# A change to a kernel

A Trainium2 kernel in raw Bass. Each change is traced through the code before it is run; then its result is given, and at the end why.

## The inputs

From the reference program:

~~~python
D_MODEL = 1024
BATCH = 1
SEQ = 256
DEPTH = 1
HEAD_DIM_A = 64
N_HEADS_A = 8
WIDTH_A = N_HEADS_A * HEAD_DIM_A
DILATED_BRANCHES = ((128, 1), (512, 4), (2048, 16))
N_HEADS_B = 8
QK_NOPE_DIM = 64
QK_ROPE_DIM = 32
V_HEAD_DIM = 64
QK_HEAD_DIM_B = QK_NOPE_DIM + QK_ROPE_DIM
Q_LORA_RANK = 768
KV_LORA_RANK = 256
WIDTH_B = N_HEADS_B * V_HEAD_DIM
ROPE_THETA = 10000.0
MIX_WIDTH = WIDTH_A + WIDTH_B
D_FF = 4 * D_MODEL
REL_BUCKETS = 32
REL_MAX_DIST = 2048
Q_BLOCK = 128
EPS = 1e-6
IN_SPLITS = (WIDTH_A, WIDTH_A, WIDTH_A, Q_LORA_RANK, KV_LORA_RANK, QK_ROPE_DIM)
IN_WIDTH = sum(IN_SPLITS)
DEPTH_2 = 2
PLE_DIM = 256
N_HEADS = 16
HEAD_DIM = 64
ATT_DIM = N_HEADS * HEAD_DIM
NSA_KV_HEADS = 4
NSA_KV_DIM = NSA_KV_HEADS * HEAD_DIM
CMP_BLOCK = 32
CMP_STRIDE = 16
CMP_HIDDEN = 256
SEL_BLOCK = 64
SEL_TOPN = 16
WINDOW = 512
NSA_Q_BLOCK = 64
NSA_PROJ = ATT_DIM + 6 * NSA_KV_DIM + 3 * N_HEADS
MOBA_KV_HEADS = 4
MOBA_KV_DIM = MOBA_KV_HEADS * HEAD_DIM
MOBA_BLOCK = 256
def setup_inputs(seed=0):
    out = dict(first_inputs(seed))
    for name, value in second_inputs(seed + 1).items():
        if name != "x":
            out[name + "_2"] = value
    return out
def setup_inputs(seed=0):
    import zlib
    import numpy as np
    out = dict(_drawn_inputs(seed))
    spreads = {}
    factors = {'qnorm_a_g': 4.199,
     'knorm_a_g': 4.011,
     'cq_norm_g': 5.852,
     'ckv_norm_g': 3.437,
     'qnorm_b_g': 3.586,
     'knorm_b_g': 3.232,
     'ln_ple_2': 5.016,
     'a_q_norm_2': 6.274,
     'a_k_norm_2': 4.851,
     'a_ck_pos_2': 7.173,
     'kv_norm_2': 3.31,
     'k_norm_shared_2': 5.31,
     'b_q_norm_2': 5.324,
     'moe_b_group_2': 6.15,
     'moe_b_expert_2': 3.996}
    for name, (base, spread) in spreads.items():
        noise = np.random.default_rng([zlib.crc32(name.encode()), seed]).standard_normal(out[name].shape)
        drawn = base * np.exp(spread * noise) if base else spread * noise
        out[name] = jnp.asarray(drawn.astype(out[name].dtype))
    for name, factor in factors.items():
        out[name] = (out[name] * factor).astype(out[name].dtype)
    return out
~~~

## The kernel

This version passes the check below. Parts that the changes do not touch are left out, as marked.

~~~python
import math
import numpy as np
TOKENS, TILES, P = 256, 2, 128
D_MODEL, KB = 1024, 8
HEADS_A, DIM_A = 8, 64
Q_RANK, KV_RANK, NOPE, ROPE = 768, 256, 64, 32
DIM_B = NOPE + ROPE
IN_WIDTH = 3 * HEADS_A * DIM_A + Q_RANK + KV_RANK + ROPE
NSA_WIDTH = 1024 + 6 * 256 + 48
HEADS, KV_HEADS, DIM = 16, 4, 64
N_CMP, CMP_PAD = 15, 16
EXPERTS, GROUPS, PER_GROUP = 32, 4, 8
SPAN = 384
MASKED = -1e30
EPS = 1e-6
SLOTS, SLOT, PAIRS = 8, 1024, 4
UNITS, RAW, UNIT = 32, 3, 3072
SORTED, SORT_TILES, EXTRA = 512, 4, 3
BLOCKS, DEPTH = EXPERTS + EXTRA, 5
# ... lines 20 to 26 left out
TABLE_WIDTH = _at
# ... lines 28 to 34 stand in the diff
def route_table():
    t = np.zeros((P, ROUTE_WIDTH), np.float32)
    def put(name, value, rows=P):
        at, width = ROUTE[name]
        t[:rows, at:at + width] = value
# ... lines 40 to 43 left out
    below = (e[:, None] < e[None]).astype(np.float32)
    put("first", np.concatenate([below, below], 1), EXPERTS)
# ... lines 46 to 51 stand in the diff
    put("tile", 1.0 * np.arange(SORT_TILES)[None])
# ... lines 53 to 60 left out
def constant_table():
    t = np.zeros((P, TABLE_WIDTH), np.float32)
    def put(name, value, rows=P):
        at, width = TABLE[name]
        t[:rows, at:at + width] = value.reshape(rows, width)
# ... lines 66 to 79 left out
    put("spread", np.tile(np.eye(CMP_PAD, dtype=np.float32), (1, 8)), CMP_PAD)
# ... lines 81 to 92 left out
def build_program(nc, a, out):
# ... lines 94 to 97 left out
    ALU, ACT, AX = mybir.AluOpType, mybir.ActivationFunctionType, mybir.AxisListType
    ds = bass.ds
    ctx = ExitStack()
    def sb(name, shape, dt=F32):
        return ctx.enter_context(nc.sbuf_tensor(name, shape, dt))
    def sem(name):
        return ctx.enter_context(nc.semaphore(name))
    bank = ctx.enter_context(nc.psum_tensor("bank", [P, 8, 512], F32))
    region = -(-nc.sbuf_base // 32) * 32
    ring = sb("ring", [P, SLOTS * SLOT + PAIRS * 2 * SLOT])
    mix_at = -(-nc.sbuf_base // 32) * 32
    mix = sb("mix", [P, TILES, D_MODEL])
    toep = sb("toep", [P, HEADS_A, SPAN])
# ... lines 111 to 127 left out
    weight_parts = nc.alloc_sbuf_tensor_at("weight_parts", [P, PAIRS, 2, SLOT], F32R,
                                           offset=region + SLOTS * SLOT * 4)
# ... lines 130 to 133 left out
    embed_turned = junk[:, 0:512].rearrange("p (k n) -> p k n", k=2)
# ... lines 135 to 139 left out
        at, width = TABLE[name]
# ... lines 141 to 144 left out
    kb = arena[:, 6784:8320].rearrange("p (t n) -> p t n", t=TILES)
# ... lines 146 to 159 stand in the diff
    sorted_low = nc.alloc_sbuf_tensor_at("sorted_low", [P, KB, SORTED], F32R, offset=rows_at)
    acc = arena[:, KB * SORTED:KB * SORTED + SORT_TILES * D_MODEL]
# ... lines 162 to 185 left out
    probT_at = -(-nc.sbuf_base // 32) * 32
    probT = sb("probT", [P, 2, SPAN])
    neg_max = sb("neg_max", [P, 4, 2])
    total = sb("total", [P, 2, 8])
    share = sb("share", [P, 8])
    part = sb("part", [P, 8, 64])
    rope = sb("rope", [P, 8, TILES, 16])
    posf = sb("posf", [P, TILES])
    place_turned = nc.alloc_sbuf_tensor_at("place_turned", [P, SORT_TILES, TOKENS], F32R, offset=probT_at + 2048)
    rope_tmp = rows[:, 1, 0:512].rearrange("p (x h d) -> p x h d", x=4, h=8)
    rope_k = sb("rope_k", [P, TILES, ROPE])
    bias_row = mix[0:HEADS_A, 0, 0:SPAN]
    spare = toep[:, :, :].rearrange("p h n -> p (h n)")
# ... lines 199 to 210 left out
    rt = sb("rt", [P, TILES, 256])
    cw = sb("cw", [P, TILES, EXPERTS])
    routes = sb("routes", [P, ROUTE_WIDTH])
    chosen = sb("chosen", [P, TILES, EXPERTS])
    picks = sb("picks", [P, 2, TILES, EXPERTS])
    slot_of = sb("slot_of", [P, 2, TILES])
    counts = sb("counts", [EXPERTS, P])
    bounds = sb("bounds", [P, 2, EXPERTS])
    home = sb("home", [P, EXPERTS])
# ... lines 220 to 225 stand in the diff
    toep_dram = nc.dram_tensor("toep_dram", [HEADS_A * P * SPAN], F32).ap()
    x_loaded, table_loaded, small_loaded, stored = (
        sem(n) for n in ("x_loaded", "table_loaded", "small_loaded", "stored"))
# ... lines 229 to 247 left out
        sem(n) for n in ("scores_made", "biased", "maxed", "probs_made", "probs_turned", "probT_ready", "values_made",
                         "mixed"))
    OPEN = 2
    c_scores, c_scored, c_shifted, c_exped, c_probs, c_turned, cT_ready, c_values, c_taken = (
        sem(n) for n in ("c_scores", "c_scored", "c_shifted", "c_exped", "c_probs", "c_turned", "cT_ready",
                         "c_values", "c_taken"))
# ... lines 254 to 256 left out
        sem(n) for n in ("doubled", "cmp_turned", "blocks_made", "cmp_hid_made", "gelu_done"))
    cmp_out_made, cmp_rows_ready, kc_turned, kcT_ready, gates_ready = (
        sem(n) for n in ("cmp_out_made", "cmp_rows_ready", "kc_turned", "kcT_ready", "gates_ready"))
    blocks_cleared, hid_turned, hid_kept = sem("blocks_cleared"), sem("hid_turned"), sem("hid_kept")
    acc_cleared = sem("acc_cleared")
    logits_made, shifted, exped, cw_ready = (sem(n) for n in ("logits_made", "shifted", "exped", "cw_ready"))
    chosen_made, counted, counts_ready, slots_made, place_made = (
        sem(n) for n in ("chosen_made", "counted", "counts_ready", "slots_made", "place_made"))
    gathered, sorted_ready, shares_made, steps_ready, masks_ready = (
        sem(n) for n in ("gathered", "sorted_ready", "shares_made", "steps_ready", "masks_ready"))
# ... lines 267 to 272 stand in the diff
        sem(n) for n in ("ex_up", "ex_silu", "ex_hid", "ex_turned", "ex_kept", "ex_down", "ex_added"))
    acc_rounded, acc_split = sem("acc_rounded"), sem("acc_split")
    hid_made, bent, hid_scaled, hid_high, hid_ready, down_made, units_added = (
        sem(n) for n in ("hid_made", "bent", "hid_scaled", "hid_high", "hid_ready", "down_made", "units_added"))
    embed_landed, embed_made, embed_taken = (sem(n) for n in ("embed_landed", "embed_made", "embed_taken"))
# ... lines 278 to 286 left out
        at = next_place[0]
# ... lines 288 to 309 left out
        layer = len(unit_at) - 1
# ... lines 311 to 328 left out
        wide = [512] * (n_cols // 512)
# ... lines 330 to 378 left out
        counts = {}
        for engine in ("act", "dve"):
# ... lines 381 to 454 left out
    l_nsa_o = linear(a["a_w_out_2"][0], KB, D_MODEL, x_parts, h, "add")
    n_moe, t_moe = [None, None], [None, None]
    n_ple, t_ple, t_embed, l_gate = ([None, None] for _ in range(4))
    def moe_and_ple(layer):
        n_moe[layer] = norm([(h, rows, D_MODEL)])
        t_embed[layer] = turn(embed[:, layer], 2, [(embed_turned, None)])
        t_moe[layer] = turn(h, KB, [(turned_x, gains[f"ln_ffn{layer}"])])
# ... lines 462 to 480 left out
    l_moba_o = linear(a["b_w_out_2"][0], KB, D_MODEL, x_parts, h, "add")
# ... lines 482 to 488 left out
    def core(heads_here, at, gate=None, add=False):
# ... lines 490 to 513 left out
        for half in range(2):
# ... lines 515 to 544 left out
    def dve_link(dve, ins):
        dve_steps[0] += 1
        ins.then_inc(dve_step, 1)
        dve.wait_ge(dve_step, dve_steps[0])
# ... lines 549 to 561 left out
        for i, (src, dest, _, r) in enumerate(n["parts"]):
# ... lines 563 to 633 left out
    def wait_turned(eng, jobs):
        for engine, s in (("act", act_turned), ("dve", dve_turned)):
            n = max((j["counts"].get(engine, 0) for j in jobs), default=0)
            if n:
                eng.wait_ge(s, n)
# ... lines 639 to 645 left out
                        pe.wait_ge(took_sem(before["engine"]), before["took"])
# ... lines 647 to 670 left out
    def split_first(eng, jobs, engine, lo=0, hi=PAIRS):
        first = jobs[0]["splits"][0]
        for number in range(first + lo, min(first + hi, jobs[0]["end"] + 1)):
            split(eng, number, engine)
    def take_linear(eng, jobs, engine):
        for group in zip(jobs[0::2], jobs[1::2]):
            for number in group[0]["splits"]:
                if number + PAIRS <= group[0]["end"]:
                    split(eng, number + PAIRS, engine)
            for j in group:
                if j["engine"] != engine:
                    continue
                eng.wait_ge(lin_made, j["made"])
                if j["rooted"]:
                    eng.wait_ge(rooted, j["rooted"])
                src = bank[:, j["m"] % 4, 0:j["width"]]
                if j["kind"] == "add":
                    nc.vector.tensor_tensor(j["dest"], j["dest"], src, ALU.add).then_inc(dve_took, 1)
                elif j["kind"] == "gate":
                    nc.scalar.activation(j["dest"], src, ACT.Sigmoid, scale=j["scale"]).then_inc(act_took, 1)
                elif j["rooted"] and engine == "act":
                    nc.scalar.activation(j["dest"], src, ACT.Copy, scale=j["scale"]).then_inc(act_took, 1)
                elif j["rooted"]:
                    nc.vector.tensor_scalar(j["dest"], src, j["scale"], None, ALU.mult).then_inc(dve_took, 1)
                elif engine == "act":
                    nc.scalar.copy(j["dest"], src).then_inc(act_took, 1)
                else:
                    nc.vector.tensor_copy(j["dest"], src).then_inc(dve_took, 1)
    def wait_took(eng, jobs):
        for engine in ("act", "dve"):
# ... lines 701 to 733 left out
        first, here = s["first"], s["heads"]
# ... lines 735 to 773 left out
        first, count = s["first"], len(s["heads"])
# ... lines 775 to 811 left out
        def link(ins):
            n_links[0] += 1
            ins.then_inc(mix_step, 1)
            dve.wait_ge(mix_step, n_links[0])
# ... lines 816 to 820 left out
                link(nc.vector.tensor_tensor(share4, share4, gates[:, :, c["at"]:c["at"] + 4, c["gate"]], ALU.mult))
# ... lines 822 to 829 left out
        first, here = s["first"], s["heads"]
# ... lines 831 to 924 left out
        for at in range(RAW):
# ... lines 926 to 943 left out
        slot = b % DEPTH
        return up_landed[slot], 32 * (layer * (BLOCKS // DEPTH) + b // DEPTH + 1)
    def low_at(layer, b):
        slot = b % DEPTH
# ... lines 948 to 951 left out
        first = BLOCKS * layer
# ... lines 953 to 1034 left out
    def dve_units(dve):
# ... lines 1036 to 1059 left out
        for t in range(TILES):
            for half in range(2):
                cols = h[:, t, half * 512:(half + 1) * 512]
                nc.vector.scalar_tensor_tensor(out=cols, in0=bank[:, 2 * t + half, :], scalar=scale[:, t:t + 1],
                                               in1=cols, op0=ALU.mult, op1=ALU.add).then_inc(units_added, 1)
    def wait_units_added(eng, s):
        eng.wait_ge(units_added, 4 * (s + 1))
    def pool_clear_acc(pool, layer):
        wait_took(pool, l_nsa_o if layer == 0 else l_moba_o)
        nc.gpsimd.memset(acc, 0.0).then_inc(acc_zeroed, 1)
    def by_chunk(x, t):
        return x[:, t, :].rearrange("p (c k) -> p k c", k=KB)
    high_rows = x_high[:, :, :].rearrange("p k n -> p (k n)").rearrange("p (t n) -> p t n", t=TILES)
    low_rows = x_low[:, :, :].rearrange("p k n -> p (k n)").rearrange("p (t n) -> p t n", t=TILES)
# ... lines 1074 to 1079 left out
    def dve_split_rows(dve, layer):
        r = n_moe[layer]["parts"][0][3]
        for t in range(TILES):
            dve.wait_ge(x_high_made, TILES * layer + t + 1)
            nc.vector.scalar_tensor_tensor(out=low_rows[:, t, :], in0=h[:, t, :], scalar=r["scale"][:, t:t + 1],
                                           in1=high_rows[:, t, :], op0=ALU.mult, op1=ALU.subtract).then_inc(x_split, 1)
    def table_of(name, n=P):
        at, width = ROUTE[name]
        return routes[0:n, at:at + width]
    def pe_route(pe, layer):
        for j in t_moe[layer]:
            wait_turned(pe, [j])
            for k in range(j["j"], j["j"] + 2):
                for t in range(TILES):
# ... lines 1094 to 1115 stand in the diff
            mm = nc.tensor.matmul(bank[0:EXPERTS, 1, 0:2], chosen[:, t, :], table_of("ones")[:, 0:2], start=t == 0,
                                  stop=t == 1)
        mm.then_inc(counted, 1)
        nc.tensor.matmul(bank[:, 2, 0:64], table_of("before"), chosen[:, :, :].rearrange("p t e -> p (t e)"), start=True,
                         stop=False, skip_group_check=True)
        nc.tensor.matmul(bank[:, 2, 32:64], table_of("ones"), chosen[:, 0, :], start=False, stop=False,
                         skip_group_check=True)
# ... lines 1123 to 1155 stand in the diff
                                         place[:, t, q * P:(q + 1) * P].bitcast(F32), ident)
        mm.then_inc(place_flipped, 1)
# ... lines 1158 to 1169 stand in the diff
        return w.rearrange("p (q k n) -> p q k n", q=2, k=KB)[:, :, 4 * j:4 * j + 4, :]
    def act_cast_expert(act, layer, b):
        act.wait_ge(*up_at(layer, b))
        if b >= 2:
            act.wait_ge(ex_up, BLOCKS * layer + b - 1)
        for j in range(2):
            nc.scalar.copy(half_of(expert_high[:, b % 2, :], j),
                           half_of(expert_w[:, b % DEPTH, 0:2048], j)).then_inc(ex_cast, 1)
    def dve_split_expert(dve, layer, b, halves=(0, 1)):
        for j in halves:
            dve.wait_ge(ex_cast, 2 * (BLOCKS * layer + b) + j + 1)
            nc.vector.tensor_tensor(half_of(expert_low[:, b % DEPTH, 0:2048], j),
# ... lines 1182 to 1190 stand in the diff
        tiles = []
        def copy_x(b):
            if b < EXPERTS and b % 8 == 0:
# ... lines 1194 to 1204 stand in the diff
                           bank[:, half, :]).then_inc(place_kept, 1)
# ... lines 1206 to 1211 stand in the diff
            if b:
# ... lines 1213 to 1217 left out
        for q in range(1, SORT_TILES):
            if q == 1:
                act.wait_ge(ex_added, first + BLOCKS)
            nc.scalar.copy(acc_high[:, q, :], acc[:, q * D_MODEL:(q + 1) * D_MODEL]).then_inc(acc_rounded, 1)
    def pe_experts(pe, layer):
        first = BLOCKS * layer
        def gate_up(b):
            pe.wait_ge(ex_copied, first + b + 1)
            pe.wait_ge(ex_copied_low, first + b + 1)
            if b >= 2:
                pe.wait_ge(ex_hid, first + b - 1)
            high, low = (w.rearrange("p (q k n) -> p k q n", q=2, k=KB)
                         for w in (expert_high[:, b % 2, :], expert_low[:, b % DEPTH, 0:2048]))
# ... lines 1231 to 1236 left out
                                          stop=k == KB - 1 and n == 2)
# ... lines 1238 to 1243 stand in the diff
        def low(b):
# ... lines 1245 to 1253 left out
        for b in range(BLOCKS + 2):
            if b < BLOCKS:
                gate_up(b)
# ... lines 1257 to 1263 stand in the diff
    def pe_combine(pe, layer):
        pe.wait_ge(ex_added, BLOCKS * (layer + 1))
# ... lines 1266 to 1269 left out
        for q in range(1, SORT_TILES):
            pe.wait_ge(acc_split, (SORT_TILES - 1) * layer + q)
# ... lines 1272 to 1278 left out
    def dve_experts(dve, layer):
        v = nc.vector
        first = BLOCKS * layer
        def hid(b):
            dve.wait_ge(ex_silu, first + b + 1)
            if b >= 2:
                dve.wait_ge(ex_turned, first + b - 1)
# ... lines 1286 to 1292 stand in the diff
            else:
                at = (b - EXPERTS + 1) * D_MODEL
# ... lines 1295 to 1298 left out
                dve.wait_ge(ex_added, first + b)
# ... lines 1300 to 1307 stand in the diff
            if b >= 3:
# ... lines 1309 to 1313 left out
        for q in range(1, SORT_TILES):
            dve.wait_ge(acc_rounded, (SORT_TILES - 1) * layer + q)
            v.tensor_tensor(acc_low[:, q, :], acc[:, q * D_MODEL:(q + 1) * D_MODEL], acc_high[:, q, :],
                            ALU.subtract).then_inc(acc_split, 1)
        dve.wait_ge(down_made, OPEN + UNITS + layer + 1)
        for t in range(TILES):
            for half in range(2):
# ... lines 1321 to 1367 stand in the diff
            dve_link(dve, ins)
        def c1(at):
            return rt[:, :, at]
        def wide(x, n):
            return x.unsqueeze(2).to_broadcast([P, TILES, n])
# ... lines 1373 to 1392 left out
        link(v.scalar_tensor_tensor(out=second_best, in0=picks[:, 0], scalar=2 * MASKED, in1=allowed, op0=ALU.mult,
                                    op1=ALU.add))
        link(v.tensor_reduce(c1(56), second_best, AX.X, ALU.max))
        first_best(second_best, c1(56), EXPERTS, table_of("rank"), picks[:, 1])
        v.tensor_tensor(chosen[:, :, :], picks[:, 0], picks[:, 1], ALU.add).then_inc(chosen_made, 1)
# ... lines 1398 to 1404 stand in the diff
                             bank[:, 2, 0:64].rearrange("p (t e) -> p t e", t=TILES).unsqueeze(1).to_broadcast(
                                 [P, 2, TILES, EXPERTS]), ALU.mult))
        link(v.tensor_reduce(slot_of[:, :, :], product, AX.X, ALU.add))
        for t in range(TILES):
            last = v.tensor_scalar(place[:, t, :], table_of("place"), slot_of[:, 0, t:t + 1], None, ALU.is_equal)
        link(last)
        for t in range(TILES):
            last = v.scalar_tensor_tensor(out=place[:, t, :], in0=table_of("place"), scalar=slot_of[:, 1, t:t + 1],
# ... lines 1413 to 1446 stand in the diff
        pe_experts(pe, layer)
# ... lines 1448 to 1452 left out
    def act_moe_and_ple(act, layer):
        take_turn(act, t_embed[layer], "act")
        take_turn(act, t_moe[layer], "act")
# ... lines 1456 to 1465 stand in the diff
        take_turn(act, t_ple[layer], "act")
# ... lines 1467 to 1471 left out
    def dve_moe_and_ple(dve, layer):
# ... lines 1473 to 1483 left out
        dve.wait_ge(embed_taken, 4 * (layer + 1))
        for g in range(2):
            take_linear(dve, l_gate[layer][2 * g:2 * g + 2], "dve")
            cols = slice(g * 512, (g + 1) * 512)
            for t in range(TILES):
                wait_took(dve, l_gate[layer][2 * g + t:2 * g + t + 1])
                nc.vector.tensor_tensor(ple_tmp[:, t, cols], ple_gate[:, t, cols], ple_y[:, t, cols],
                                        ALU.mult).then_inc(gated, 1)
                dve.wait_ge(gated, 4 * layer + 2 * g + t + 1)
                nc.vector.tensor_tensor(h[:, t, cols], h[:, t, cols], ple_tmp[:, t, cols], ALU.add).then_inc(ple_done, 1)
# ... lines 1494 to 1497 left out
        for wait in c["waits"]:
            sp.wait_ge(*wait)
        sp.dma_start(c["view"], c["src"]).then_inc(c["landed"][0], 16)
    def sp_embed(sp, layer):
        sp.wait_ge(mixed, (att_m["first"] if layer == 0 else n_heads[0]) // 4)
        sp.dma_start(embed_w, a["ple_w_proj_2"][layer].rearrange("(p k) n -> p k n", k=2)).then_inc(embed_landed, 16)
    @block.sync
    def _(sp):
# ... lines 1506 to 1525 left out
    def _(pool):
        steps = [0]
        def link(ins):
            steps[0] += 1
            ins.then_inc(pool_step, 1)
            pool.wait_ge(pool_step, steps[0])
        g = nc.gpsimd
        cleared_keys = [0]
        def clear_keys(keys):
            for x in range(2):
# ... lines 1536 to 1538 left out
# ... lines 1539 to 1544 stand in the diff
        pool.wait_ge(bias_row_ready, 1)
        pool.dma_start(toep_dram.rearrange("(h p n) -> h p n", h=HEADS_A, p=P),
                       bias_row[:, :].unsqueeze(1).to_broadcast([HEADS_A, P, SPAN])).then_inc(toep_spread, 16)
# ... lines 1548 to 1593 left out
# ... lines 1594 to 1605 stand in the diff
# ... lines 1606 to 1728 left out
    def _(act):
# ... lines 1730 to 1806 left out
        for i in range(2):
            act.wait_ge(hid_turned, i + 1)
            nc.scalar.copy(cmp_hid[:, i].rearrange("p c n -> p (c n)"), bank[:, 2 * i + 1, 0:128]).then_inc(hid_kept, 1)
# ... lines 1810 to 1814 left out
        split_first(act, l_nsa_o, "act", 0, 1)
# ... lines 1816 to 1821 stand in the diff
# ... lines 1822 to 1846 left out
        split_first(act, l_moba_o, "act", 0, 1)
# ... lines 1848 to 1853 stand in the diff
    @block.vector
    def _(dve):
        v = nc.vector
        def link(ins):
            dve_link(dve, ins)
# ... lines 1859 to 1893 left out
        link(v.scalar_tensor_tensor(out=rope[:, 3], in0=rope[:, 4], scalar=-1.0, in1=rope[:, 4], op0=ALU.mult,
                                    op1=ALU.max))
# ... lines 1896 to 1968 left out
        v.tensor_reduce(r_kc["sum"], cmp_sq[:, :, :], AX.X, ALU.add).then_inc(sums_ready, 1)
# ... lines 1970 to 1987 left out
# ... lines 1988 to 1994 stand in the diff
# ... lines 1995 to 2019 left out
# ... lines 2020 to 2026 stand in the diff
# ... lines 2027 to 2051 left out
~~~

## The check

Each version is built for the chip and then run in the instruction-level simulator with its race detector on. The run must end, and the outputs must be finite and agree with the reference within bounds. A version can fail by a data race, a semaphore race, a deadlock, NaN or inf, wrong values, a read of memory that it has not written, or a refusal by the build. The simulator fills memory that was never written with NaN and refuses most reads of bytes that still belong to an earlier tile.

## Change 1, to the kernel above

~~~diff
--- before.py
+++ after.py
@@ -28,7 +28,7 @@
 ROUTE = {}
 _at = 0
 for _name, _width in (("place", SORTED), ("before", 128), ("ones", 128), ("first", 64), ("bounds", 64), ("expert", 32),
-                      ("rank", 32), ("edge", EXTRA), ("extra", EXTRA), ("slot", SORT_TILES), ("tile", SORT_TILES)):
+                      ("rank", 32), ("pack", 32), ("below", EXTRA), ("next", SORT_TILES), ("edge", EXTRA), ("extra", EXTRA), ("slot", SORT_TILES), ("tile", SORT_TILES)):
     ROUTE[_name] = (_at, _width)
     _at += _width
 ROUTE_WIDTH = _at
@@ -46,6 +46,9 @@
     put("bounds", np.concatenate([below, e[:, None] <= e[None]], 1), EXPERTS)
     put("expert", e[None])
     put("rank", EXPERTS - e[None])
+    put("pack", 4.0 ** (e % 8)[None])
+    put("below", 128.0 * np.arange(1, EXTRA + 1)[None] - 1)
+    put("next", q + 1 + 128.0 * np.arange(SORT_TILES)[None])
     put("edge", 128.0 * np.arange(1, EXTRA + 1)[None])
     put("extra", 1.0 * np.arange(1, EXTRA + 1)[None])
     put("slot", q + 128.0 * np.arange(SORT_TILES)[None])
@@ -146,14 +149,14 @@
     kvb = second[:, :].rearrange("p (t n) -> p t n", t=TILES)
     moba_q = arena[:, 0:2048].rearrange("p (t n) -> p t n", t=TILES)
     moba_kv = arena[:, 2048:3072].rearrange("p (t n) -> p t n", t=TILES)
-    ple_y = toep[:, :, :].rearrange("p h n -> p (h n)")[:, 1024:3072].rearrange("p (t n) -> p t n", t=TILES)
+    ple_y = nc.alloc_sbuf_tensor_at("ple_y", [P, TILES, 5 * D_MODEL], F32, offset=mix_at - 4 * D_MODEL)[:, :, 0:D_MODEL]
     embed_w = arena[:, 0:2048].rearrange("p (k n) -> p k n", k=2)
     ple_gate = arena[:, 2048:4096].rearrange("p (t n) -> p t n", t=TILES)
     ple_tmp = arena[:, 4096:6144].rearrange("p (t n) -> p t n", t=TILES)
     expert_w = nc.alloc_sbuf_tensor_at("expert_w", [P, DEPTH, UNIT], F32, offset=region)
     place = nc.alloc_sbuf_tensor_at("place", [P, TILES, SORTED], F32R, offset=work_at)
     expert_low = nc.alloc_sbuf_tensor_at("expert_low", [P, DEPTH, UNIT], F32R, offset=region)
-    expert_high = nc.alloc_sbuf_tensor_at("expert_high", [P, 2, 2048], F32R, offset=region + DEPTH * UNIT * 4)
+    expert_high = nc.alloc_sbuf_tensor_at("expert_high", [P, 2, 2048], F32R, offset=mix_at)
     block_high = nc.alloc_sbuf_tensor_at("block_high", [P, 2, KB, P], F32R, offset=x_high_at)
     block_low = nc.alloc_sbuf_tensor_at("block_low", [P, 2, KB, P], F32R, offset=work_at + 4096)
     sorted_high = nc.alloc_sbuf_tensor_at("sorted_high", [P, KB, SORTED], F32R, offset=arena_at)
@@ -220,6 +223,11 @@
     steps_i = sb("steps_i", [P, EXPERTS + EXTRA], mybir.dt.int32)
     home_w = sb("home_w", [P, EXPERTS])
     extra_w = sb("extra_w", [P, EXTRA])
+    shares = sb("shares", [P, SORT_TILES, EXPERTS])
+    reached, packed, words = sb("reached", [P, SORT_TILES + 1, EXPERTS]), sb("packed", [P, EXPERTS]), sb("words", [P, 4])
+    beyond, extras = (sb(n, [P, EXTRA, EXPERTS])[:, :, :] for n in ("beyond", "extras"))
+    step_links = [0]
+    mask_a, mask_b = (part[:, 4 * i:4 * i + 4, 0:32] for i in range(2))
     strays = sb("strays", [P, EXTRA])
     scratch = probT[:, :, :].rearrange("p a n -> p (a n)")
     silus, hids, hidTs = (junk[:, 256 * i:256 * i + 256].rearrange("p (b n) -> p b n", b=2) for i in range(3))
@@ -267,6 +275,8 @@
     place_flipped, place_kept, acc_zeroed = sem("place_flipped"), sem("place_kept"), sem("acc_zeroed")
     up_landed = [sem(f"up_landed{i}") for i in range(DEPTH)]
     low_landed = [sem(f"low_landed{i}") for i in range(DEPTH)]
+    step_link = sem("step_link")
+    bounds_kept, shares_kept = sem("bounds_kept"), sem("shares_kept")
     sorted_split, ex_cast, ex_split = sem("sorted_split"), sem("ex_cast"), sem("ex_split")
     ex_copied, ex_copied_low = sem("ex_copied"), sem("ex_copied_low")
     ex_up, ex_silu, ex_hid, ex_turned, ex_kept, ex_down, ex_added = (
@@ -1094,22 +1104,23 @@
                     mm = nc.tensor.matmul(bank[:, t, 0:36], turned_x[:, k, t * P:(t + 1) * P],
                                           route_w[:, layer, k, :], start=k == 0, stop=k == KB - 1)
         mm.then_inc(logits_made, 1)
-    def pe_embed(pe, layer):
-        wait_turned(pe, t_embed[layer])
-        pe.wait_ge(embed_landed, 16 * (layer + 1))
-        wait_turned(pe, t_moe[layer])
-        for t in range(TILES):
-            for half in range(2):
-                for k in range(2):
-                    mm = nc.tensor.matmul(bank[:, 4 + 2 * t + half, :], embed_turned[:, k, t * P:(t + 1) * P],
-                                          embed_w[:, k, half * 512:(half + 1) * 512], start=k == 0, stop=k == 1)
-                mm.then_inc(embed_made, 1)
-    def act_embed(act, layer):
-        for t in range(TILES):
-            for half in range(2):
-                act.wait_ge(embed_made, 4 * layer + 2 * t + half + 1)
-                nc.scalar.copy(ple_y[:, t, half * 512:(half + 1) * 512], bank[:, 4 + 2 * t + half, :]).then_inc(
-                    embed_taken, 1)
+    EMBED_BANKS = ((4, 5), (0, 3))
+    SORT_BANKS = (4, 5, 6, 7, 0, 1, 3, 2)
+    def pe_embed(pe, layer, t):
+        if t == 0:
+            wait_turned(pe, t_embed[layer])
+            pe.wait_ge(embed_landed, 16 * (layer + 1))
+            wait_turned(pe, t_moe[layer])
+        for half in range(2):
+            for k in range(2):
+                mm = nc.tensor.matmul(bank[:, EMBED_BANKS[t][half], :], embed_turned[:, k, t * P:(t + 1) * P],
+                                      embed_w[:, k, half * 512:(half + 1) * 512], start=k == 0, stop=k == 1)
+            mm.then_inc(embed_made, 1)
+    def act_embed(act, layer, t):
+        for half in range(2):
+            act.wait_ge(embed_made, 4 * layer + 2 * t + half + 1)
+            nc.scalar.copy(ple_y[:, t, half * 512:(half + 1) * 512], bank[:, EMBED_BANKS[t][half], :]).then_inc(
+                embed_taken, 1)
     def pe_places(pe, layer):
         pe.wait_ge(chosen_made, layer + 1)
         for t in range(TILES):
@@ -1123,33 +1134,36 @@
         pe.wait_ge(counts_ready, layer + 1)
         nc.tensor.matmul(bank[:, 2, 0:64], counts[:, :], table_of("first", EXPERTS), start=False, stop=True,
                          skip_group_check=True)
-        nc.tensor.matmul(bank[:, 2, 64:128], counts[:, :], table_of("bounds", EXPERTS), start=True, stop=True,
+        nc.tensor.matmul(bank[:, 1, 64:128], counts[:, :], table_of("bounds", EXPERTS), start=True, stop=True,
                          skip_group_check=True).then_inc(slots_made, 1)
     def pe_gather(pe, layer):
         pe.wait_ge(x_high_made, TILES * (layer + 1))
         pe.wait_ge(place_made, layer + 1)
         for half in range(2):
+            if half:
+                pe.wait_ge(embed_taken, 4 * (layer + 1))
+                pe.wait_ge(bounds_kept, layer + 1)
             for k in range(4 * half, 4 * half + 4):
-                if half:
-                    pe.wait_ge(sorted_split, KB * layer + k - 3)
                 for t in range(TILES):
-                    nc.tensor.matmul(bank[:, k % 4 + 4, :], by_chunk(high_rows, t)[:, k, :], place[:, t, :],
+                    nc.tensor.matmul(bank[:, SORT_BANKS[k], :], by_chunk(high_rows, t)[:, k, :], place[:, t, :],
                                      start=t == 0, stop=False)
             pe.wait_ge(x_split, TILES * (layer + 1))
             for k in range(4 * half, 4 * half + 4):
                 for t in range(TILES):
-                    mm = nc.tensor.matmul(bank[:, k % 4 + 4, :], by_chunk(low_rows, t)[:, k, :], place[:, t, :],
+                    mm = nc.tensor.matmul(bank[:, SORT_BANKS[k], :], by_chunk(low_rows, t)[:, k, :], place[:, t, :],
                                           start=False, stop=t == 1)
                 mm.then_inc(gathered, 1)
     def pe_shares(pe, layer):
         pe.wait_ge(cw_ready, layer + 1)
+        pe.wait_ge(sorted_split, KB * layer + 3)
         for q in range(SORT_TILES):
             for t in range(TILES):
-                mm = nc.tensor.matmul(bank[:, 3, q * EXPERTS:(q + 1) * EXPERTS],
+                mm = nc.tensor.matmul(bank[:, 6, q * EXPERTS:(q + 1) * EXPERTS],
                                       place[:, t, q * P:(q + 1) * P].bitcast(F32), cw[:, t, :], start=t == 0,
                                       stop=t == 1)
         mm.then_inc(shares_made, 1)
     def pe_flip_places(pe, layer):
+        pe.wait_ge(sorted_split, KB * layer + 6)
         for q in range(SORT_TILES):
             for t in range(TILES):
                 mm = nc.tensor.transpose(bank[:, q // 2, (q % 2) * 256 + t * P:(q % 2) * 256 + (t + 1) * P],
@@ -1158,12 +1172,12 @@
     def act_sort(act, layer):
         for k in range(KB):
             act.wait_ge(gathered, KB * layer + k + 1)
-            nc.scalar.activation(sorted_high[:, k, :], bank[:, 4 + k % 4, :], ACT.Copy,
+            nc.scalar.activation(sorted_high[:, k, :], bank[:, SORT_BANKS[k], :], ACT.Copy,
                                  scale=gains[f"ln_ffn{layer}"][:, k:k + 1]).then_inc(sorted_ready, 1)
     def dve_sort(dve, layer):
         for k in range(KB):
             dve.wait_ge(sorted_ready, KB * layer + k + 1)
-            nc.vector.scalar_tensor_tensor(out=sorted_low[:, k, :], in0=bank[:, 4 + k % 4, :],
+            nc.vector.scalar_tensor_tensor(out=sorted_low[:, k, :], in0=bank[:, SORT_BANKS[k], :],
                                            scalar=gains[f"ln_ffn{layer}"][:, k:k + 1], in1=sorted_high[:, k, :],
                                            op0=ALU.mult, op1=ALU.subtract).then_inc(sorted_split, 1)
     def half_of(w, j):
@@ -1182,9 +1196,8 @@
                                     half_of(expert_w[:, b % DEPTH, 0:2048], j),
                                     half_of(expert_high[:, b % 2, :], j), ALU.subtract).then_inc(ex_split, 1)
     def tiles_of(eng, b):
-        _, tiles = nc.values_load_multi_w_load_instructions(steps_i[0:1, b:b + 8], engines=[eng.engine], min_val=0,
-                                                            max_val=SORT_TILES - 1)
-        return tiles
+        packed = eng.value_load(steps_i[0:1, b // 8:b // 8 + 1], min_val=0, max_val=4 ** 8 - 1)
+        return [(packed >> 2 * j) & 3 for j in range(8)]
     def act_experts(act, layer):
         first = BLOCKS * layer
         act.wait_ge(steps_ready, layer + 1)
@@ -1194,11 +1207,13 @@
                 tiles.extend(tiles_of(act, b))
             at = tiles[b] * P if b < EXPERTS else (b - EXPERTS + 1) * P
             nc.scalar.copy(block_high[:, b % 2], sorted_high[:, :, ds(at, P)]).then_inc(ex_copied, 1)
-            nc.scalar.copy(block_low[:, b % 2], sorted_low[:, :, ds(at, P)]).then_inc(ex_copied_low, 1)
+            if b >= 2:
+                nc.scalar.copy(block_low[:, b % 2], sorted_low[:, :, ds(at, P)]).then_inc(ex_copied_low, 1)
         act.wait_ge(sorted_ready, KB * (layer + 1))
-        act.wait_ge(sorted_split, KB * (layer + 1))
         copy_x(0)
         copy_x(1)
+        act.wait_ge(shares_made, layer + 1)
+        nc.scalar.copy(shares[:, :, :].rearrange("p q e -> p (q e)"), bank[:, 6, 0:128]).then_inc(shares_kept, 1)
         act.wait_ge(place_flipped, layer + 1)
         for half in range(2):
             nc.scalar.copy(place_turned[:, 2 * half:2 * half + 2, :].rearrange("p q n -> p (q n)"),
@@ -1206,6 +1221,7 @@
         def keep(b):
             act.wait_ge(ex_turned, first + b + 1)
             nc.scalar.copy(hidTs[:, b % 2, :], bank[:, 6 + b % 2, 0:P]).then_inc(ex_kept, 1)
+        act.wait_ge(sorted_split, KB * (layer + 1))
         for b in range(BLOCKS):
             act.wait_ge(ex_up, first + b + 1)
             nc.scalar.activation(silus[:, b % 2, :], bank[:, 4 + b % 2, 0:P], ACT.Silu).then_inc(ex_silu, 1)
@@ -1238,6 +1254,8 @@
             mm.then_inc(ex_up, 1)
         def turn_hid(b):
             pe.wait_ge(ex_hid, first + b + 1)
+            if b == 0:
+                pe.wait_ge(shares_kept, layer + 1)
             if b >= 2:
                 pe.wait_ge(ex_kept, first + b - 1)
             nc.tensor.transpose(bank[:, 6 + b % 2, 0:P], hids[:, b % 2, :], ident).then_inc(ex_turned, 1)
@@ -1257,7 +1275,6 @@
             if 1 <= b <= BLOCKS:
                 turn_hid(b - 1)
             if b == 2:
-                pe.wait_ge(masks_ready, layer + 1)
                 pe.wait_ge(place_kept, 2 * (layer + 1))
             if b >= 2:
                 low(b - 2)
@@ -1286,7 +1303,7 @@
             v.tensor_tensor(hids[:, b % 2, :], silus[:, b % 2, :], bank[:, 4 + b % 2, P:2 * P], ALU.mult).then_inc(ex_hid, 1)
         def add(b):
             if b < EXPERTS:
-                if b % 8 == 0:
+                if b and b % 8 == 0:
                     tiles.extend(tiles_of(dve, b))
                 at = tiles[b] * D_MODEL
                 share_of = home_w[:, b:b + 1]
@@ -1300,8 +1317,12 @@
             v.scalar_tensor_tensor(out=here, in0=bank[:, 2 * (b % 2):2 * (b % 2) + 2, :].rearrange("p b n -> p (b n)"),
                                    scalar=share_of, in1=here, op0=ALU.mult, op1=ALU.add).then_inc(ex_added, 1)
         tiles = []
-        dve_split_expert(dve, layer, 1)
-        dve_masks(dve, layer)
+        dve.wait_ge(steps_ready, layer + 1)
+        tiles.extend(tiles_of(dve, 0))
+        dve.wait_ge(sorted_split, KB * (layer + 1))
+        for b in range(2):
+            v.tensor_copy(block_low[:, b % 2], sorted_low[:, :, ds(tiles[b] * P, P)]).then_inc(ex_copied_low, 1)
+        dve.wait_ge(masks_ready, layer + 1)
         dve.wait_ge(acc_zeroed, layer + 1)
         for b in range(BLOCKS):
             hid(b)
@@ -1321,47 +1342,62 @@
                 cols = h[:, t, half * 512:(half + 1) * 512]
                 v.tensor_tensor(cols, cols, bank[:, 2 * t + half, :], ALU.add).then_inc(units_added, 1)
     def act_route(act, layer):
+        act.wait_ge(shifted, layer + 1)
+        nc.scalar.activation(rt[:, :, 168:173], rt[:, :, 160:165], ACT.Exp).then_inc(exped, 1)
         act.wait_ge(counted, layer + 1)
         nc.scalar.copy(counts[:, :], bank[0:EXPERTS, 1, 0:1].to_broadcast([EXPERTS, P])).then_inc(counts_ready, 1)
-        act.wait_ge(shifted, layer + 1)
-        nc.scalar.activation(rt[:, :, 168:173], rt[:, :, 160:165], ACT.Exp).then_inc(exped, 1)
+        act.wait_ge(slots_made, layer + 1)
+        nc.scalar.copy(bounds[:, :, :].rearrange("p a e -> p (a e)"), bank[:, 1, 64:128]).then_inc(bounds_kept, 1)
         nc.scalar.preload_act_table(ACT.Silu)
-    def dve_masks(dve, layer):
-        v = nc.vector
+    def pool_steps(pool, layer):
+        g = nc.gpsimd
         def link(ins):
-            dve_link(dve, ins)
-        def c1(at):
-            return rt[:, :, at]
-        def wide(x, n):
-            return x.unsqueeze(2).to_broadcast([P, TILES, n])
+            ins.then_inc(step_link, 1)
+            step_links[0] += 1
+            pool.wait_ge(step_link, step_links[0])
         def over(x, n):
             return x.unsqueeze(1).to_broadcast([P, n, EXPERTS])
         def along(name, n):
             return table_of(name).unsqueeze(2).to_broadcast([P, n, EXPERTS])
         starts, ends = bounds[:, 0, :], bounds[:, 1, :]
-        dve.wait_ge(exped, layer + 1)
-        link(v.tensor_reduce(c1(37), rt[:, :, 168:172], AX.X, ALU.add))
-        link(v.scalar_tensor_tensor(out=c1(38), in0=c1(172), scalar=1.0, in1=c1(37), op0=ALU.add, op1=ALU.mult))
-        link(v.reciprocal(c1(57), c1(38)))
-        link(v.tensor_tensor(c1(58), c1(57), c1(172), ALU.mult))
-        by_first, by_second = rt[:, :, 176:208], rt[:, :, 208:240]
-        v.tensor_tensor(by_first, picks[:, 0], wide(c1(57), EXPERTS), ALU.mult)
-        link(v.tensor_tensor(by_second, picks[:, 1], wide(c1(58), EXPERTS), ALU.mult))
-        v.tensor_tensor(cw[:, :, :], by_first, by_second, ALU.add).then_inc(cw_ready, 1)
-        in0, in1 = (scratch[:, 256 + i * 128:384 + i * 128].rearrange("p (q e) -> p q e", q=SORT_TILES) for i in (0, 1))
-        v.tensor_tensor(in0, over(starts, SORT_TILES), along("slot", SORT_TILES), ALU.is_le)
-        link(v.tensor_tensor(in1, over(ends, SORT_TILES), along("slot", SORT_TILES), ALU.is_gt))
-        link(v.tensor_tensor(in0, in0, in1, ALU.mult))
-        dve.wait_ge(shares_made, layer + 1)
-        link(v.tensor_tensor(in0, in0, bank[:, 3, 0:128].rearrange("p (q e) -> p q e", q=SORT_TILES), ALU.mult))
-        link(v.tensor_tensor(in1, over(home[:, :], SORT_TILES), along("tile", SORT_TILES), ALU.is_equal))
-        link(v.tensor_tensor(in1, in1, in0, ALU.mult))
-        link(v.tensor_reduce(home_w[:, :], in1.rearrange("p q e -> p e q"), AX.X, ALU.add))
-        in1 = scratch[:, 0:96].rearrange("p (x e) -> p x e", x=EXTRA)
-        link(v.tensor_tensor(in1, over(home[:, :], EXTRA), along("extra", EXTRA), ALU.is_lt))
-        link(v.tensor_tensor(in1, in1, in0[:, 1:SORT_TILES, :], ALU.mult))
-        v.tensor_reduce(extra_w[:, :], in1, AX.X, ALU.add).then_inc(masks_ready, 1)
-        dve.wait_ge(masks_ready, layer + 1)
+        pool.wait_ge(bounds_kept, layer + 1)
+        def positive(x):
+            link(g.tensor_scalar(x, x, 0.0, 1.0, ALU.max, ALU.min))
+        def fold(x, total, n):
+            while n > 2:
+                n //= 2
+                link(g.tensor_tensor(x[:, :, 0:n], x[:, :, 0:n], x[:, :, n:2 * n], ALU.add))
+            return g.tensor_tensor(total, x[:, :, 0], x[:, :, 1], ALU.add)
+        passed = reached[:, 1:SORT_TILES]
+        g.tensor_tensor(passed, over(starts, EXTRA), along("below", EXTRA), ALU.subtract)
+        link(g.tensor_tensor(beyond, over(ends, EXTRA), along("edge", EXTRA), ALU.subtract))
+        positive(passed)
+        positive(beyond)
+        link(g.tensor_tensor(home[:, :], passed[:, 0], passed[:, 1], ALU.add))
+        link(g.tensor_tensor(home[:, :], home[:, :], passed[:, 2], ALU.add))
+        link(g.tensor_tensor(packed[:, :], home[:, :], table_of("pack"), ALU.mult))
+        link(fold(packed[:, :].rearrange("p (w j) -> p w j", w=4), words[:, 0:4], 8))
+        g.tensor_copy(steps_i[:, 0:4], words[:, 0:4])
+        link(g.tensor_tensor(extras, beyond, passed, ALU.mult))
+        link(g.tensor_tensor(extras, beyond, extras, ALU.subtract))
+        link(g.tensor_tensor(extras, extras, over(table_of("expert"), EXTRA), ALU.mult))
+        link(fold(extras, strays[:, :], EXPERTS))
+        g.tensor_copy(steps_i[:, EXPERTS:EXPERTS + EXTRA], strays[:, :]).then_inc(steps_ready, 1)
+        g.tensor_tensor(mask_a, along("next", SORT_TILES), over(starts, SORT_TILES), ALU.subtract)
+        link(g.tensor_tensor(mask_b, over(ends, SORT_TILES), along("slot", SORT_TILES), ALU.subtract))
+        positive(mask_a)
+        positive(mask_b)
+        link(g.tensor_tensor(mask_a, mask_a, mask_b, ALU.mult))
+        link(g.tensor_tensor(mask_b, reached[:, 0:SORT_TILES], reached[:, 1:SORT_TILES + 1], ALU.subtract))
+        pool.wait_ge(shares_kept, layer + 1)
+        link(g.tensor_tensor(mask_a, mask_a, shares[:, :, :], ALU.mult))
+        link(g.tensor_tensor(mask_b, mask_b, mask_a, ALU.mult))
+        link(g.tensor_tensor(extras, mask_a[:, 1:SORT_TILES], passed, ALU.mult))
+        link(g.tensor_tensor(extras, mask_a[:, 1:SORT_TILES], extras, ALU.subtract))
+        link(g.tensor_tensor(mask_b[:, 0:2], mask_b[:, 0:2], mask_b[:, 2:4], ALU.add))
+        g.tensor_tensor(home_w[:, :], mask_b[:, 0], mask_b[:, 1], ALU.add)
+        fold(extras, extra_w[:, :], EXPERTS).then_inc(masks_ready, 1)
+        pool.wait_ge(masks_ready, layer + 1)
     def dve_route(dve, layer):
         v = nc.vector
         def link(ins):
@@ -1398,7 +1434,15 @@
         link(v.tensor_tensor(rt[:, :, 160:164], groups, wide(c1(36), 4), ALU.subtract))
         v.tensor_tensor(c1(164), c1(56), c1(46), ALU.subtract).then_inc(shifted, 1)
         dve.wait_ge(chosen_made, layer + 1)
-        dve_split_expert(dve, layer, 0, (0,))
+        dve.wait_ge(exped, layer + 1)
+        link(v.tensor_reduce(c1(37), rt[:, :, 168:172], AX.X, ALU.add))
+        link(v.scalar_tensor_tensor(out=c1(38), in0=c1(172), scalar=1.0, in1=c1(37), op0=ALU.add, op1=ALU.mult))
+        link(v.reciprocal(c1(57), c1(38)))
+        link(v.tensor_tensor(c1(58), c1(57), c1(172), ALU.mult))
+        by_first, by_second = rt[:, :, 176:208], rt[:, :, 208:240]
+        v.tensor_tensor(by_first, picks[:, 0], wide(c1(57), EXPERTS), ALU.mult)
+        link(v.tensor_tensor(by_second, picks[:, 1], wide(c1(58), EXPERTS), ALU.mult))
+        v.tensor_tensor(cw[:, :, :], by_first, by_second, ALU.add).then_inc(cw_ready, 1)
         dve.wait_ge(slots_made, layer + 1)
         product = scratch[:, 0:128].rearrange("p (a t e) -> p a t e", a=2, t=TILES)
         link(v.tensor_tensor(product, picks[:, :, :, :],
@@ -1413,34 +1457,16 @@
                                           in1=place[:, t, :], op0=ALU.is_equal, op1=ALU.add)
         last.then_inc(place_made, 1)
         dve_split_rows(dve, layer)
-        link(v.tensor_copy(bounds[:, :, :].rearrange("p a e -> p (a e)"), bank[:, 2, 64:128]))
-        starts, ends = bounds[:, 0, :], bounds[:, 1, :]
-        link(v.tensor_scalar(home[:, :], starts, 128.0, None, ALU.is_ge))
-        for edge in (256.0, 384.0):
-            link(v.scalar_tensor_tensor(out=home[:, :], in0=starts, scalar=edge, in1=home[:, :], op0=ALU.is_ge,
-                                        op1=ALU.add))
-        link(v.tensor_copy(steps_i[:, 0:EXPERTS], home[:, :]))
-        def over(x, n):
-            return x.unsqueeze(1).to_broadcast([P, n, EXPERTS])
-        def along(name, n):
-            return table_of(name).unsqueeze(2).to_broadcast([P, n, EXPERTS])
-        in0, in1 = (scratch[:, i * 128:i * 128 + 96].rearrange("p (x e) -> p x e", x=EXTRA) for i in (0, 1))
-        v.tensor_tensor(in0, over(starts, EXTRA), along("edge", EXTRA), ALU.is_lt)
-        link(v.tensor_tensor(in1, over(ends, EXTRA), along("edge", EXTRA), ALU.is_gt))
-        link(v.tensor_tensor(in0, in0, in1, ALU.mult))
-        link(v.tensor_tensor(in0, in0, over(table_of("expert"), EXTRA), ALU.mult))
-        link(v.tensor_reduce(strays[:, :], in0, AX.X, ALU.add))
-        v.tensor_copy(steps_i[:, EXPERTS:EXPERTS + EXTRA], strays[:, :]).then_inc(steps_ready, 1)
-        dve_split_expert(dve, layer, 0, (1,))
         dve_sort(dve, layer)
     def pe_moe_and_ple(pe, layer):
         pe_turn(pe, t_embed[layer])
         wait_took(pe, l_nsa_o if layer == 0 else l_moba_o)
         pe_turn(pe, t_moe[layer])
         pe_route(pe, layer)
-        pe_embed(pe, layer)
+        pe_embed(pe, layer, 0)
         pe_places(pe, layer)
-        pe.wait_ge(embed_taken, 4 * (layer + 1))
+        pe_embed(pe, layer, 1)
+        pe.wait_ge(embed_taken, 4 * layer + 2)
         pe_gather(pe, layer)
         pe_shares(pe, layer)
         pe_flip_places(pe, layer)
@@ -1456,10 +1482,9 @@
         act_norm(act, n_moe[layer])
         nc.scalar.preload_act_table(ACT.Exp)
         act_split_rows(act, layer)
-        act_cast_expert(act, layer, 0)
-        act_embed(act, layer)
+        act_embed(act, layer, 0)
         act_route(act, layer)
-        act_cast_expert(act, layer, 1)
+        act_embed(act, layer, 1)
         act_sort(act, layer)
         act_experts(act, layer)
         split_first(act, l_gate[layer], "act", 0, 2)
@@ -1539,6 +1564,8 @@
                 pool.wait_ge(keys_cleared, cleared_keys[0])
         g.memset(zeros[:, :], 0.0)
         g.memset(kcT[:, :, :], 0.0)
+        g.memset(reached[:, 0:1, :], 1.0)
+        g.memset(reached[:, SORT_TILES:SORT_TILES + 1, :], 0.0)
         g.memset(eps[:, :], EPS).then_inc(cleared, 1)
         for dest, src in small:
             pool.dma_start(dest, src, allow_slow_non_contiguous=True).then_inc(small_loaded, 16)
@@ -1594,12 +1621,14 @@
         scale_heads(g, nks, scales(r_nk, 0, 4), pool_scaled)
         scale_heads(g, nkw, scales(r_nk, 4, 4), pool_scaled)
         pool_clear_acc(pool, 0)
+        pool_steps(pool, 0)
         pool.wait_ge(scale_ready, 6)
         scale_heads(g, mk, scales(r_mk, 0, 4), pool_scaled)
         pool.wait_ge(pool_scaled, 5)
         pool.wait_ge(lin_made, l_q[-1]["made"])
         clear_keys(mkT)
         pool_clear_acc(pool, 1)
+        pool_steps(pool, 1)
     @block.tensor
     def _(pe):
         pe.sem_inc(down_made, OPEN)
@@ -1816,6 +1845,8 @@
         take_turn(act, t_mix2, "act")
         split_first(act, l_nsa_o, "act", 1)
         take_linear(act, l_nsa_o, "act")
+        act_cast_expert(act, 0, 0)
+        act_cast_expert(act, 0, 1)
         nc.scalar.preload_act_table(ACT.Sqrt)
         wait_took(act, l_nsa_o)
         act_moe_and_ple(act, 0)
@@ -1848,6 +1879,8 @@
         take_turn(act, t_mix3, "act")
         split_first(act, l_moba_o, "act", 1)
         take_linear(act, l_moba_o, "act")
+        act_cast_expert(act, 1, 0)
+        act_cast_expert(act, 1, 1)
         nc.scalar.preload_act_table(ACT.Sqrt)
         wait_took(act, l_moba_o)
         act_moe_and_ple(act, 1)
@@ -1988,7 +2021,10 @@
         split_first(dve, l_nsa_o, "dve", 0, 1)
         take_turn(dve, t_mix2, "dve")
         split_first(dve, l_nsa_o, "dve", 1)
-        take_linear(dve, l_nsa_o, "dve")
+        take_linear(dve, l_nsa_o[0:2], "dve")
+        dve_split_expert(dve, 0, 0)
+        dve_split_expert(dve, 0, 1)
+        take_linear(dve, l_nsa_o[2:], "dve")
         wait_took(dve, l_nsa_o)
         dve_moe_and_ple(dve, 0)
         split_first(dve, l_kv, "dve", 0, 2)
@@ -2020,7 +2056,10 @@
         split_first(dve, l_moba_o, "dve", 0, 1)
         take_turn(dve, t_mix3, "dve")
         split_first(dve, l_moba_o, "dve", 1)
-        take_linear(dve, l_moba_o, "dve")
+        take_linear(dve, l_moba_o[0:2], "dve")
+        dve_split_expert(dve, 1, 0)
+        dve_split_expert(dve, 1, 1)
+        take_linear(dve, l_moba_o[2:], "dve")
         wait_took(dve, l_moba_o)
         dve_moe_and_ple(dve, 1)
     ctx.close()
~~~

### Trace

1. Hunks in order.
- ROUTE gains `pack` (32), `below` (3) and `next` (4), and `route_table` fills them.
- `ple_y` moves to `mix_at - 4096` with row stride 5*D_MODEL. `expert_high` moves to `mix_at`.
- New SBUF: `shares`, `reached`, `packed`, `words`, `beyond`, `extras`. `mask_a/b` are views of `part`. New semaphores: `step_link`, `bounds_kept`, `shares_kept`.
- Embed uses banks 4,5 then 0,3. Bounds go to bank 1, gather uses `SORT_BANKS`, shares use bank 6, and the flip waits on `sorted_split`.
- `tiles_of` loads one packed word. ACT makes `block_low` only for b>=2, DVE for b=0,1. ACT keeps shares in SBUF.
- The PE wait on `shares_kept` is added and its wait on `masks_ready` removed.
- `dve_masks` is replaced by `pool_steps`. The `cw` work moves into `dve_route`.
- Casts and splits of experts 0 and 1 move next to the output linears. Pool memsets the two ends of `reached`.

2. Is the new table arithmetic right? `passed = starts - (128i-1)`, clamped to 0..1, is 1 exactly when starts >= 128i. `beyond` is 1 when ends > 128i. `home` sums three passed rows. Packing by 4^(e%8) reaches at most 3*21845 = 65535, exact in fp32, and `max_val=4 ** 8 - 1` matches. `fold` with n=8 adds 4+4, then 2+2, then the final pair; n=32 works the same way. Expert 0 takes bits 0-1 of word 0, and expert 31 takes bits 14-15 of word 3.

3. Are the masks right? `next - starts` = slot+1-start is at least 1 when start <= slot, and `ends - slot` is positive when the slot is inside. `reached[q]-reached[q+1]` selects q = home, given `reached[0]=1` and `reached[4]=0`, both memset. For the extras, mask*(1-passed) equals the old `is_lt` product. All operands are SBUF, so the rule that GpSimd cannot touch PSUM is kept: bounds and shares arrive through ACT copies.

4. PSUM banks.
- Bounds in bank 1 use start=True after `counts_ready`, so the counts were already read. Gather half 1 writes banks 0,1,3,2 after all of `embed_taken`, after `bounds_kept`, and after `place_made` (DVE is finished with bank 2).
- Shares in bank 6 follow `sorted_split` +3, and k=2 is `SORT_BANKS[2]`=6.
- The flip writes banks 0 and 1 (k=4,5) after +6.
- `turn_hid(0)` into bank 6 waits for `shares_kept`.
- `low(0)` waits for `place_kept`.
- `gate_up` into banks 4,5 follows DVE's block copies, which come after all the splits. The banks close.

5. Is there a wait cycle? ACT waits for `steps_ready`. Pool gives it after `bounds_kept`, which ACT issued earlier. Pool then waits for `shares_kept`; ACT issues that after `shares_made`, which needs `cw_ready` and `sorted_split` +3. DVE delivers both before it waits for `masks_ready`. No cycle shows. The loads behind the early casts are gated in left-out lines.

6. Who increments `ex_copied_low`? Before the change it was ACT alone. Now DVE runs `for b in range(2): v.tensor_copy(block_low[:, b % 2], ...).then_inc(ex_copied_low, 1)`, and ACT increments it from `copy_x(b)` for b >= 2. PE waits by value: `pe.wait_ge(ex_copied_low, first + b + 1)`. For layer 0 (first = 0):
- `gate_up(0)` needs 1, met by DVE's first copy, and then gives `ex_up` = 1.
- `gate_up(1)` needs 2, meant to be DVE's second copy.
- ACT passes `act.wait_ge(ex_up, first + b + 1)` at b=0 on value 1. That proves only DVE's first copy.

ACT primes `copy_x(0)` and `copy_x(1)`, so a two-buffer loop refills with block b+2 once `ex_up` b has passed. The exact refill line is left out, but the priming of two points to `copy_x(2)` at b=0. No printed wait puts DVE's second increment before that one.

7. Could an earlier ACT wait order it? Before the loop ACT waits on `shares_made`, `place_flipped` and `sorted_split` = 8. DVE makes its copies after the last of these, so none covers them. `keep(0)` waits on `ex_turned`, which needs DVE's `hid(0)` after the copies, but it sits under `if b:` and is not run at b=0. So the count can become 2 from DVE's first and ACT's block 2, and PE starts `gate_up(1)` with block 1's low part unproven. The same holds at first = 35 for layer 1.

8. Does the new `ple_y` survive until its read? The ring is 16384 floats. `expert_w` takes 0..15359. `ple_y[:,0]` takes 15360..16383. `expert_high` takes 16 KiB from `mix_at`, and `ple_y[:,1]` takes the next 4 KiB, toep floats 2048..3071. These do not collide with each other. But `weight_parts` [P,4,2,1024] starts at ring float 8192, so pair 3, part 1 is floats 15360..16383: exactly `ple_y[:,0]`. The gate linear runs after the experts, with `split_first(act, l_gate[layer], "act", 0, 2)` and `split(eng, number + PAIRS, engine)`. With 1024 columns and eight k-blocks it would fill every pair. Only afterwards does DVE read `ple_y[:, t, cols]`. The body of `split` and the gate's definition are left out, but the shapes point to tile 0 being overwritten by weight parts. The old `ple_y` lay wholly in toep, clear of the ring.

9. Remaining places. `mask_a/b` in `part` are touched after `bounds_kept`, past the attention work. `place` (4 KiB at `work_at`) ends where `block_low` begins. Splitting `l_nsa_o` into `[0:2]` and `[2:]` keeps the pairs whole. The early cast overwrites mix after its turns were taken; later users of toep floats below 2048 are not printed.

10. Weighing. Two faults stand. The mixed increments on `ex_copied_low` are met first, in the first layer's expert loop, on any schedule where the detector compares order rather than luck. The overwritten `ple_y[:,0]` comes later, at the gate; it would show as a race on those bytes. The forecast is a semaphore race at PE's wait for block 1, with wrong values as the runner-up.

Verdict before the run: it fails with a semaphore race (chance of passing: 10 in 100).

### Result

The version failed with a data race.

~~~text
RaceCondition: Single-core race (core 0)
WRITE(place_turned_66) without proper synchronization with prior op WRITE(part) which is Pool instruction #134, but this WRITE is only synchronized with Pool instructions through #129.
Prior Instruction I-1002 :  PL TensorTensor wait:S[step_link]>=20 out=[dt.float32@part_set:[[512, 128], [64, 4], [1, 32]]] in=[dt.float32@part_set:[[512, 128], [64, 4], [1, 32]], dt.float32@part_set+256:[[512, 128], [64, 4], [1, 32]]] op=AluOpType.mult  update:S[step_link]++1
Current Instruction I-8119 : ACT TensorCopy wait:S[place_flipped]>=1 out=[dt.float32r@place_turned_66_set:[[1024, 128], [1, 512]]] in=[dt.float32@bank_set:[[4096, 128], [1, 512]]]  update:S[place_kept]++1
~~~

## Trying a fix

Pool #134 is the product written to `mask_a`, in `part`; ACT's `place_turned` copy knows Pool only through #129. `probT` ends at byte 3072, `neg_max`, `total` and `share` end at 3200, and `part` runs to 5248. `place_turned` covers 2048 to 6144 from the same base, hence all of `part`. ACT waits for `place_flipped`, never for Pool's masks. The line placing `mask_a` and `mask_b` in `part` set it off. They need bytes free until `masks_ready`. `scratch[:, 256:512]` ends at byte 2048 and held the old masks; this placement needs no ACT wait or new space. Two more printed slips are mended: ACT's third increment of `ex_copied_low` must follow DVE's two, and tile 0 of `ple_y` must leave `weight_parts` before the gate likely overwrites it.

~~~diff
--- before.py
+++ after.py
@@ -150,5 +150,6 @@
     moba_q = arena[:, 0:2048].rearrange("p (t n) -> p t n", t=TILES)
     moba_kv = arena[:, 2048:3072].rearrange("p (t n) -> p t n", t=TILES)
-    ple_y = nc.alloc_sbuf_tensor_at("ple_y", [P, TILES, 5 * D_MODEL], F32, offset=mix_at - 4 * D_MODEL)[:, :, 0:D_MODEL]
+    ple_y = toep[:, :, :].rearrange("p h n -> p (h n)")[:, 1024:3072].rearrange("p (t n) -> p t n", t=TILES)
+    ple_first = nc.alloc_sbuf_tensor_at("ple_first", [P, D_MODEL], F32, offset=mix_at - 4 * D_MODEL)
     embed_w = arena[:, 0:2048].rearrange("p (k n) -> p k n", k=2)
     ple_gate = arena[:, 2048:4096].rearrange("p (t n) -> p t n", t=TILES)
@@ -228,7 +229,8 @@
     beyond, extras = (sb(n, [P, EXTRA, EXPERTS])[:, :, :] for n in ("beyond", "extras"))
     step_links = [0]
-    mask_a, mask_b = (part[:, 4 * i:4 * i + 4, 0:32] for i in range(2))
     strays = sb("strays", [P, EXTRA])
     scratch = probT[:, :, :].rearrange("p a n -> p (a n)")
+    mask_a, mask_b = (scratch[:, 256 + i * 128:384 + i * 128].rearrange("p (q e) -> p q e", q=SORT_TILES)
+                      for i in range(2))
     silus, hids, hidTs = (junk[:, 256 * i:256 * i + 256].rearrange("p (b n) -> p b n", b=2) for i in range(3))
     toep_dram = nc.dram_tensor("toep_dram", [HEADS_A * P * SPAN], F32).ap()
@@ -1120,6 +1122,7 @@
         for half in range(2):
             act.wait_ge(embed_made, 4 * layer + 2 * t + half + 1)
-            nc.scalar.copy(ple_y[:, t, half * 512:(half + 1) * 512], bank[:, EMBED_BANKS[t][half], :]).then_inc(
-                embed_taken, 1)
+            cols = slice(half * 512, (half + 1) * 512)
+            dest = ple_y[:, t, cols] if t else ple_first[:, cols]
+            nc.scalar.copy(dest, bank[:, EMBED_BANKS[t][half], :]).then_inc(embed_taken, 1)
     def pe_places(pe, layer):
         pe.wait_ge(chosen_made, layer + 1)
@@ -1209,4 +1212,6 @@
             nc.scalar.copy(block_high[:, b % 2], sorted_high[:, :, ds(at, P)]).then_inc(ex_copied, 1)
             if b >= 2:
+                if b == 2:
+                    act.wait_ge(ex_copied_low, first + 2)
                 nc.scalar.copy(block_low[:, b % 2], sorted_low[:, :, ds(at, P)]).then_inc(ex_copied_low, 1)
         act.wait_ge(sorted_ready, KB * (layer + 1))
@@ -1235,4 +1240,5 @@
             if q == 1:
                 act.wait_ge(ex_added, first + BLOCKS)
+                nc.scalar.copy(ple_y[:, 0, :], ple_first[:, :])
             nc.scalar.copy(acc_high[:, q, :], acc[:, q * D_MODEL:(q + 1) * D_MODEL]).then_inc(acc_rounded, 1)
     def pe_experts(pe, layer):
~~~

The masks end where `place_turned` begins, and DVE's `product` uses only floats 0 to 127. The new ACT wait counts DVE copies that depend on no later ACT work. Tile 0 moves to its old place after `ex_added` shows `expert_high` free, and later `acc_rounded` increments order DVE behind it. No SBUF total grows. The risks are left-out users of `scratch`, of the ring tail or of `toep`, and another race around the early casts. Chance of passing: 69 in 100.

The patched version passed the check.

The pass confirms that moving the masks off `part` removes the reported overlap; on that fault it is a cure, with no wait added and no part of the change given up. The patched version was not run on a chip. The `b == 2` wait and the `ple_first` copy were not tested alone, and both rest partly on left-out lines: the refill of block 2, and the gate's use of the last weight pair. The increment that the try calls ACT's third is the semaphore's third in the layer and ACT's first, and it would also be safe if it were ordered after PE's wait.

## Why change 1 failed

The rule, from the message, is that two engines' writes to the same bytes need an ordering wait. Before the change `part` held no masks and the mask work ran on DVE in `scratch`, below the start of `place_turned`; that placement protected these lines. A chip could be harmed: the Trainium skill's architecture overview calls unsynced concurrent access to the same memory a real hazard. After `shares_kept`, Pool still reads and rewrites the masks while ACT may be filling `place_turned`.

The trace in hindsight. Step 9 went wrong: "`mask_a/b` in `part` are touched after `bounds_kept`, past the attention work". It assumed that only attention used those bytes. Step 1 had noted the views, but no step laid out what else covers `part`.

Steps 6 and 7, on `ex_copied_low`, were not refuted: the run stopped on another fault, so that race is likely but was not shown. Unless ordered after PE's wait, ACT's increment is safe only when ordered after the DVE increments which that wait counts; the patched version supplies this with `act.wait_ge(ex_copied_low, first + 2)`. Step 10 wrongly ranked this fault first: the `place_turned` copies come before the expert loop.

Step 8's `ple_y[:,0]` under `weight_parts` is likewise likely and was not shown by a run. The patched version keeps tile 0 there only through the experts, then copies it back to `toep`.

To carry over. When temporaries go into a borrowed buffer, work out in bytes every tensor that covers the bytes they use. Then find what orders each access to those bytes against the new accesses, wherever at least one of the two is a write.
